# A change to a kernel

A Trainium2 kernel in raw Bass. Each change is traced through the code before it is run; then its result is given, and at the end why.

## The inputs

From the reference program:

~~~python
D_MODEL = 2048
BATCH = 1
SEQ = 256
DEPTH = 1
HEAD_DIM = 128
N_HEADS_DIFF = 6
N_HEADS_MOBA = 4
N_HEADS_DIL = 6
N_SELF_HEADS = N_HEADS_DIFF + N_HEADS_MOBA + N_HEADS_DIL
W_DIFF = N_HEADS_DIFF * HEAD_DIM
W_MOBA = N_HEADS_MOBA * HEAD_DIM
W_DIL = N_HEADS_DIL * HEAD_DIM
MIX_WIDTH = W_DIFF + W_MOBA + W_DIL
DIFF_QK_DIM = HEAD_DIM // 2
Q_BLOCK = 128
MOBA_BLOCK = 256
MOBA_TOPK = 3
MOBA_Q_CHUNK = 64
DIL_PAIRS = ((128, 1), (512, 4), (2048, 16))
DIL_BLOCK = 128
N_BUCKETS = 32
REL_MAX_DIST = 2048
N_MEM = 256
N_MEM_HEADS = 4
MEM_WIDTH = N_MEM_HEADS * HEAD_DIM
D_FF = 5632
CONV_WIDTH = 3
NORM_EPS = 1e-6
NEG_INF = -1e30
MIX_WIDTH_2 = D_MODEL
NSA_HEADS = 8
NSA_KV_HEADS = 2
HEAD_DIM_2 = MIX_WIDTH_2 // 2 // NSA_HEADS
NSA_WIDTH = NSA_HEADS * HEAD_DIM_2
GQA_GROUP = NSA_HEADS // NSA_KV_HEADS
KV_WIDTH = NSA_KV_HEADS * HEAD_DIM_2
ROPE_DIM = HEAD_DIM_2 // 4
ROPE_THETA = 500000.0
CMP_LEN = 32
CMP_STRIDE = 16
CMP_HIDDEN = 2 * HEAD_DIM_2
SEL_LEN = 64
def setup_inputs(seed=0):
    out = dict(first_inputs(seed))
    for name, value in second_inputs(seed + 1).items():
        if name != "x":
            out[name + "_2"] = value
    return out
def setup_inputs(seed=0):
    import zlib
    import numpy as np
    out = dict(_drawn_inputs(seed))
    spreads = {}
    factors = {'g_mix': 2.874,
     'diff_subln': 4.049,
     'g_cross': 8.0,
     'g_mem': 8.0,
     'g_ffn': 3.803,
     'conv_b': 8.0,
     'ff1_pre_g_2': 4.503,
     'ff1_post_g_2': 6.37,
     'mix_pre_g_2': 3.498,
     'mix_post_g_2': 13.6,
     'cmp_pos_k_2': 8.0,
     'nsa_gate_b_2': 50.085,
     'conv_b_2': 3.144,
     'rg_b_a_2': 54.164,
     'rg_b_i_2': 40.398,
     'attn_out_g_2': 27.918,
     'rec_out_g_2': 27.885,
     'ff2_pre_g_2': 22.925,
     'ff2_post_g_2': 37.391,
     'ple_pre_g_2': 34.612,
     'ple_post_g_2': 25.516,
     'cmp_pos_v_2': 6.571}
    for name, (base, spread) in spreads.items():
        noise = np.random.default_rng([zlib.crc32(name.encode()), seed]).standard_normal(out[name].shape)
        drawn = base * np.exp(spread * noise) if base else spread * noise
        out[name] = __import__('jax').numpy.asarray(drawn.astype(out[name].dtype))
    for name, factor in factors.items():
        out[name] = (out[name] * factor).astype(out[name].dtype)
    return out
~~~

## The kernel

This version passes the check below. Parts that the changes do not touch are left out, as marked.

~~~python
import math
from contextlib import ExitStack
import numpy as np
import concourse.bass as bass
from concourse import mybir
F32 = mybir.dt.float32
F32R = mybir.dt.float32r
I32 = mybir.dt.int32
ALU = mybir.AluOpType
ACT = mybir.ActivationFunctionType
AX_X = mybir.AxisListType.X
P = 128
# ... lines 13 to 19 left out
LEAD = 4
# ... lines 21 to 38 left out
PHASES = [("w_in", 5, 8), ("w_in_b", 7, 8), ("w_out", 4, 8), ("w_ck", 1, 8), ("w_cq", 1, 8), ("w_cv", 1, 8), ("w_co", 4, 2),
# ... lines 40 to 42 left out
PH = {}
_u = _c = 0
for _name, _cbs, _upc in PHASES:
    PH[_name] = dict(name=_name, u0=_u, c0=_c, cbs=_cbs, upc=_upc)
    _u += 84 if _name == "nsa" else _cbs * _upc
    _c += _cbs
# ... lines 49 to 55 stand in the diff
LAG = [3 if h < 6 else 2 for h in HEADS]
OUT_AT = [h if h < 6 else ([42, 43, 6, 7][h - 6] if h < 10 else 36 + h - 10) for h in range(16)]
def place_of(step, after):
# ... lines 59 to 62 left out
def stage_units():
    late = [("w", e, 512 * cb, u) for e, cb in ((1, 3), (2, 4), (3, 1)) for u in range(8)]
    cmp = [("c", c, u) for c in (1, 0) for u in range(8)]
    rec = [("w", 5 + j, 2584 + 512 * j, (u + 4 * (j == 3)) % 8) for j in range(4) for u in range(8)]
    units = [("w", 0, 0, u) for u in range(8)]
# ... lines 68 to 81 stand in the diff
RG_BANKS = [2, 3, 7, 2, 3, 7, 2, 3]
XC_LO = [8, 9, 10, 11, 14, 15, 18, 19]
OUT_GROUPS = [(0, 4), (4, 8), (8, 12), (12, 14), (14, 16)]
# ... lines 85 to 115 left out
class Chain:
# ... lines 117 to 121 left out
    def wait(self):
        self.eng.wait_ge(self.sem, self.n + self.reg)
    def __call__(self, ins):
        self.tick(ins)
        self.wait()
    def enter(self, i, per):
        self.first, self.per, self.reg = self.n, per, i * per
# ... lines 129 to 131 left out
def run_blocks(eng, ph, block, chain=None, per=0, peel=0):
# ... lines 133 to 147 left out
def program(nc, a, out):
    with ExitStack() as ctx:
# ... lines 150 to 166 left out
        OPR = sb("OPR", "op", [P, DC, 2, T], F32R)
        OPF = sb("OPF", "op", [P, 8192])
        HR = sb("HR", "h", [P, FC, 2, T], F32R)
        HF = sb("HF", "h", [P, FC * 512])
# ... lines 171 to 174 left out
        S = sb("S", "s", [P, 2688])
# ... lines 176 to 179 left out
        SM = sb("SM", "sm", [P, 64])
        acc = ctx.enter_context(nc.psum_tensor("acc", [P, 8, 512], F32))
# ... lines 182 to 185 left out
        hi_done, lo_done, units_used = sem("hi_done"), sem("lo_done"), sem("units_used")
        t1_full, acc_free = sem("t1_full"), sem("acc_free")
        xs_hi, xs_lo = sem("xs_hi"), sem("xs_lo")
# ... lines 189 to 191 left out
        tab_loaded, lam_loaded, mem_loaded = sem("tab_loaded"), sem("lam_loaded"), sem("mem_loaded")
# ... lines 193 to 195 left out
        var_ready, rstd_ready = sem("var_ready"), sem("rstd_ready")
# ... lines 197 to 200 left out
        rt_ps, rt_sb, rt_out, bias_loaded = sem("rt_ps"), sem("rt_sb"), sem("rt_out"), sem("bias_loaded")
# ... lines 202 to 226 left out
        r_sig, r_h, y_done = sem("r_sig"), sem("r_h"), sem("y_done")
# ... lines 228 to 259 left out
        NORMS = ["mix", "mem", "cross", "ffn", "final", "ff1_pre", "ff1_post", "mix_pre",
                 "attn", "rec", "mix_post", "ff2_pre", "ff2_post", "ple_pre", "ple_post"]
        N = {n: i for i, n in enumerate(NORMS)}
# ... lines 263 to 272 left out
        XS = {}
# ... lines 274 to 341 left out
        def _(sp):
# ... lines 343 to 392 left out
            for s, unit in enumerate(STAGE):
# ... lines 394 to 399 left out
                elif unit[0] == "g":
# ... lines 401 to 416 left out
            for n, (first, last) in enumerate(OUT_GROUPS):
                sp.wait_ge(out_done, n + 1)
                sp.dma_start(out.rearrange("(c p) t -> p c t", p=P)[:, first:last, :], X[:, first:last, :])\
# ... lines 420 to 422 left out
        def _(pe):
            def stat(name, src, bank=7, wait=True):
                pe.wait_ge(colsum_ready, N[name] + 1)
                pe.wait_ge(ones_set, 3)
                pe.matmul(acc[:, bank, 0:T], ones[:, :], src, start=True, stop=True).then_inc(stat_ready, 1)
                if wait:
                    pe.wait_ge(var_ready, N[name] + 1)
            colsum = S[:, 1024:1280]
# ... lines 431 to 434 left out
            def post_stat(name):
                pe.wait_ge(colsum_ready, N[name] + 1)
                pe.wait_ge(acc_free, last_of(PH[UNDER[name]]))
                pe.matmul(acc[:, post_bank(name), 0:T], ones[:, :], colsum, start=True, stop=False)
# ... lines 439 to 448 left out
                pe.wait_ge(var_ready, N[name] + 1)
            def late_stat(norm, ph):
                pe.wait_ge(acc_free, ph["c0"] + (2 if ph["name"] in PAIRED else 0 if ph["name"] == "ple_gb" else 1))
                pe.wait_ge(colsum_ready, N[norm] + 1)
                pe.wait_ge(ones_set, 3)
                pe.matmul(acc[:, stat_bank(ph), 0:T], ones[:, :], colsum, start=True, stop=True).then_inc(stat_ready, 1)
            def gemm(name, opr, ready, tiles=4, norm=None, after=None, cross=False, half=None):
# ... lines 456 to 458 left out
                late = 0 if name == "ple_gb" else 2 if name in PAIRED else 1
                def block(c, i):
                    paired = name in PAIRED and isinstance(i, int) and c == 0
                    if name in PAIRED and isinstance(i, int) and c == 1:
                        return
# ... lines 464 to 478 stand in the diff
                        for k in range(chunks):
                            if half is not None and v == 0 and paired:
                                pe.wait_ge(xs_lo, half + k + 1)
                            x = opr(chunks * u + k)
                            last = u == ph["upc"] - 1 and k == chunks - 1
                            first = u == 0 and k == 0
                            for t in range(tiles):
# ... lines 486 to 489 left out
                                mm = pe.matmul(acc[:, b + t, 0:T], wl[:, s, col:col + P], x[:, 0, :],
                                               start=False, stop=last and t % 2 == 0)
                                if t % 2 == 1 and not first:
# ... lines 493 to 502 stand in the diff
                    if after:
                        after(c)
# ... lines 505 to 512 stand in the diff
                s = n % SLOTS
                pe.wait_ge(lo_done, n + 1)
                for k in range(2):
                    for t in range(4):
# ... lines 517 to 521 left out
                        mm = pe.matmul(dst, w_lo, ks[k][:, 0, :], start=False, stop=last and k == 1,
                                       skip_group_check=True)
                mm.then_inc(units_used, 1)
# ... lines 525 to 554 left out
            def values(p):
                pe.wait_ge(a_pt, p + 1)
                pe.wait_ge(v_nat, p + 1)
                if p >= 7:
                    pe.wait_ge(xs_lo, XS["attn1"] + 3 + p - 6)
                elif p >= 1:
# ... lines 561 to 580 left out
            for s in range(56):
                g, u = PH["w_in_b"]["c0"] + s // 8, s % 8
                if u == 0:
                    pe.wait_ge(acc_free, g - 1)
                unit(PH["w_in_b"]["u0"] + s, g, [OPR[:, 2 * u + k, :, :] for k in range(2)], u == 0, u == 7)
# ... lines 586 to 599 stand in the diff
            Pm = [S[:, 512 * h:512 * (h + 1)] for h in range(4)]
            PTm = [HF[:, 8192 + 512 * h:8192 + 512 * (h + 1)] for h in range(4)]
            def v_unit(n, u):
# ... lines 603 to 612 left out
                mm.then_inc(units_used, 1)
# ... lines 614 to 631 left out
            def m_values(h):
                pe.wait_ge(m_pt, h + 1)
                if h >= 2:
                    pe.wait_ge(xs_lo, XS["catt"] + h - 1)
# ... lines 636 to 640 left out
            for u in range(8):
                v_unit(PH["w_cv"]["u0"] + u, u)
                if u == 0:
                    pe.wait_ge(rstd_ready, N["mem"] + 1)
# ... lines 645 to 647 left out
                if u - 3 in M_SCORES:
                    m_turn(M_SCORES.index(u - 3))
                if u in M_SCORES:
                    m_scores(M_SCORES.index(u))
# ... lines 652 to 656 left out
            gemm("w_co", lambda k: OPR[:, 4 + k, :, :], lambda u: pe.wait_ge(xs_lo, XS["catt"] + 2 * (u + 1)))
            def from_hidden(f):
                return (lambda k: HR[:, k, :, :]), (lambda u: pe.wait_ge(hid_lo, 11 * f + u // 2 + 1))
            gemm("up", *from_op(XS["ffn"]), half=XS["ffn"], norm="ffn")
            gemm("down", *from_hidden(0))
            post_stat("final")
            gemm("ff1_up", *from_op(XS["ff1"]), half=XS["ff1"], norm="ff1_pre")
# ... lines 664 to 666 left out
            n0, g0 = PH["nsa"]["u0"], PH["nsa"]["c0"]
# ... lines 668 to 671 left out
            def gate_unit(n, g, u):
                s = n % SLOTS
                pe.wait_ge(lo_done, n + 1)
                for k in range(8):
                    x, first, last = OPR[:, 8 * u + k, :, :], u == 0 and k == 0, u == 1 and k == 7
# ... lines 677 to 680 left out
                mm.then_inc(units_used, 1)
            def cmp_unit(n, c, u):
# ... lines 683 to 694 left out
                mm.then_inc(units_used, 1)
            def gate_pairs(n, r):
# ... lines 697 to 699 left out
                for j in range(4):
# ... lines 701 to 704 left out
                    if q >= 3:
                        pe.wait_ge(r_sig, q - 2)
# ... lines 707 to 715 left out
                mm.then_inc(units_used, 1)
# ... lines 717 to 809 left out
            for s, item in enumerate(STAGE):
                n = n0 + s
                if item[0] == "w":
                    _, e, _, u = item
                    first, last = u == (4 if e == 8 else 0), u == (3 if e == 8 else 7)
                    if first:
                        pe.wait_ge(acc_free, g0 + e - 1)
                    unit(n, g0 + e, [OPR[:, 2 * u + k, :, :] for k in range(2)], first, last)
                elif item[0] == "c":
                    cmp_unit(n, item[1], item[2])
                elif item[0] == "g":
# ... lines 821 to 827 left out
                if s == 2:
                    pe.wait_ge(var_ready, N["mix_pre"] + 1)
                rope(s)
                if s in (25, 38):
                    turn_values((25, 38).index(s))
# ... lines 833 to 840 left out
                if s - 4 in NSTART:
                    n_values(NSTART.index(s - 4))
                if s - 3 in NSTART:
# ... lines 844 to 849 stand in the diff
                    pe.wait_ge(acc_free, PH["wo_a"]["c0"] + c - 1)
                pe.wait_ge(xs_lo, XS["nsa"] + 2 * u + 2)
                unit(PH["wo_a"]["u0"] + n, PH["wo_a"]["c0"] + c, [OPR[:, 8 + 2 * u + k, :, :] for k in range(2)],
                     u == 0, u == 3)
                if n == 2:
                    stat("attn", colsum, wait=False)
            for n in range(16):
# ... lines 857 to 859 left out
                pe.wait_ge(xs_lo, XS["nsa"] + 8 + 2 * u + 2)
                unit(PH["wo_r"]["u0"] + n, PH["wo_r"]["c0"] + c, [OPR[:, 2 * u + k, :, :] for k in range(2)],
                     u == 0, u == 3)
                if n == 2:
                    pe.wait_ge(var_ready, N["attn"] + 1)
                    stat("rec", colsum, wait=False)
            pe.wait_ge(var_ready, N["rec"] + 1)
            post_stat("mix_post")
            gemm("ff2_up", *from_op(XS["ff2"]), half=XS["ff2"], norm="ff2_pre")
            gemm("ff2_down", *from_hidden(2))
            post_stat("ff2_post")
            from_p = (lambda k: HR[:, 8 + k, :, :]), (lambda u: pe.wait_ge(xs_lo, XS["p"] + 1))
            gemm("ple_gate", *from_op(XS["ple"]), half=XS["ple"])
            gemm("ple_p", *from_p)
            gemm("ple_gb", *from_op(XS["ple"]), norm="ple_pre")
# ... lines 875 to 877 left out
        def _(act):
            act.dma_start(vec[:, :], a["vec"]).then_inc(vec_loaded, 16)
            act.dma_start(SM[0:24, 56:57], a["gate_b"]).then_inc(gb_loaded, 16)
            act.dma_start(ident[:, :], a["cst"][:, 0:P]).then_inc(cst_loaded, 16)
            act.dma_start(HF[0:32, 0:16], a["table"]).then_inc(tab_loaded, 16)
            act.dma_start(HF[0:32, 512:1024], a["onehot"]).then_inc(tab_loaded, 16)
            act.dma_start(HF[0:16, 1024:1536], a["diag"]).then_inc(tab_loaded, 16)
            act.dma_start(T2[:, 0, :], a["lam"].rearrange("a n -> (a n)").partition_broadcast(P))\
               .then_inc(lam_loaded, 16)
            def split(u, i, upc=0):
                s = u % SLOTS
                act.wait_ge(raw_full[s], i * (2 * upc * 16 // SLOTS) + 16 * (u // SLOTS + 1))
                if u >= SLOTS:
                    act.wait_ge(units_used, i * (2 * upc) + (u - SLOTS + 1))
                act.activation(wh[:, s, :], raw[:, s, :], ACT.Copy).then_inc(hi_done, 1)
            def splits(ph, c, i, first=0, end=None):
                for u in range(first, ph["upc"] if end is None else end):
                    n = ph["u0"] + c * ph["upc"] + u + LEAD
                    if n < UNITS:
                        split(n, i, ph["upc"])
            def take(ph, c, i, tiles=4, used=None):
                g = ph["c0"] + c
                if used is None:
                    act.wait_ge(units_used, i * (2 * ph["upc"]) + (ph["u0"] + (c + 1) * ph["upc"]))
                else:
                    act.wait_ge(units_used, used)
# ... lines 904 to 919 left out
            def take_halves(ph, name):
                g = last_of(ph)
                b = bank_of(g)
                act.wait_ge(units_used, ph["u0"] + ph["cbs"] * ph["upc"])
# ... lines 924 to 926 left out
            def post_squares(name):
                src, done, count = last_quarter(name)
                act.wait_ge(colsum_ready, N[name] + 1)
# ... lines 930 to 959 left out
            def std(name, width=D, bank=7, factor=1.0):
                act.wait_ge(stat_ready, N[name] + 1)
                act.wait_ge(ones_set, 3)
                act.activation(S[:, 2304:2304 + T], acc[:, bank, 0:T], ACT.Sqrt, scale=1.0 / (width * factor * factor),
                               bias=SM[:, 60:61] if factor == 1.0 else SM[:, 61:62]).then_inc(var_ready, 1)
            def prep(src, gain, dst, norm=None, ph=None, sq=None, start=0):
                paired = ph and ph["name"] in PAIRED
# ... lines 967 to 1002 left out
            act.activation(SM[:, LAMS + 2:LAMS + 4], SM[:, LAMS:LAMS + 2], ACT.Exp).then_inc(lam_exp, 1)
# ... lines 1004 to 1010 left out
            gemm("w_in", bias_tiles, norm="mix")
# ... lines 1012 to 1023 left out
            def exps(m):
# ... lines 1025 to 1030 left out
                act.activation(P_sb[m % 2][:, 256:384], S_sb[m % 2][:, 256:384], ACT.Exp,
                               bias=SM[:, NMX + i + 1:NMX + i + 2],
                               accum_out=SM[:, SUM + i + 1:SUM + i + 2]).then_inc(a_p, 1)
# ... lines 1034 to 1074 left out
            for s in range(STEPS):
                split(PH["w_in_b"]["u0"] + s + LEAD, 0)
                attention(s)
                if s == 58:
                    act.wait_ge(a_o, 12)
                    act.dma_start(HF[:, MEMF:MEMF + 4096].rearrange("p (c t) -> p c t", t=T),
                                  a["mem"].rearrange("(c p) t -> p c t", p=P)).then_inc(mem_loaded, 16)
# ... lines 1082 to 1086 left out
                if s == 81:
                    std("mem")
            act.wait_ge(units_used, PH["w_ck"]["u0"])
            prep(lambda c: X[:, c, :], "g_cross", lambda c: HR[:, c, 0, :], "cross", PH["w_ck"], "cross")
            take(PH["w_ck"], 0, 0)
            splits(PH["w_cq"], 0, 0, 0, 4)
            std("cross", bank=(bank_of(PH["w_cq"]["c0"]) + 4) % 8 + 3)
            splits(PH["w_cq"], 0, 0, 4)
# ... lines 1095 to 1097 left out
            def m_exp(h):
                act.wait_ge(m_mx, h + 1)
                i = 2 * (h % 4)
                act.activation(Pm[h][:, 0:T], acc[:, h % 2, 0:T], ACT.Exp, scale=SCALE,
                               bias=SM[:, NMX + i:NMX + i + 1], accum_out=SM[:, SUM + i:SUM + i + 1])
                act.activation(Pm[h][:, T:2 * T], acc[:, h % 2, T:2 * T], ACT.Exp, scale=SCALE,
# ... lines 1104 to 1110 stand in the diff
                    h = M_SCORES.index(u - 3)
                    act.wait_ge(m_tp, h + 1)
                    act.activation(PTm[h], acc[:, 2 + h % 2, :], ACT.Copy).then_inc(m_pt, 1)
            act.wait_ge(units_used, PH["w_co"]["u0"])
            act.wait_ge(m_col, 1)
            act.activation(HF[:, MV + 512:MV + 1024], acc[:, 5, :], ACT.Copy, scale=SM[:, 59:60]).then_inc(m_vnat, 1)
# ... lines 1117 to 1130 stand in the diff
            SIL = S[:, 1024:2048].rearrange("p (c t) -> p c t", t=T)
            def ff_up(name, f, conv, norm):
                ph = PH[name]
# ... lines 1134 to 1155 left out
                def pair(j, i):
                    n = 11 * f + j + 1
                    splits(ph, 2 * j, i, 3 if j == 1 else 0)
                    take(ph, 2 * j, i)
                    if conv:
                        splits(ph, 2 * j + 1, i, 0, 1)
                    silu(j, i, G, n, lambda: splits(ph, 2 * j + 1, i, 1, 3))
                    splits(ph, 2 * j + 1, i, 3 if conv else 0)
# ... lines 1164 to 1181 left out
            split(PH["nsa"]["u0"] + LEAD, 0)
            std("mix_pre", bank=stat_bank(PH["in_c"]))
            n0, g0 = PH["nsa"]["u0"], PH["nsa"]["c0"]
            ptt = HF[:, NPT:NPT + 768].rearrange("p (b n) -> p b n", b=2)
            SEG = [(384, 399), (399, 414), (0, P), (P, 3 * P), (416, 416 + P), (416 + P, 416 + 3 * P)]
            def n_exp(h):
# ... lines 1188 to 1190 left out
                for i, (lo, hi) in enumerate(SEG):
                    e = act.activation(nsa_e[h % 2][:, lo:hi], nsa_s[h % 2][:, lo:hi], ACT.Exp,
                                       bias=SM[:, 8 * (h % 2) + i:8 * (h % 2) + i + 1],
                                       accum_out=SM[:, NSUM[h % 2] + i:NSUM[h % 2] + i + 1])
# ... lines 1195 to 1205 left out
            def gate_sigmoids(r, pairs):
                for j in pairs:
                    q = 4 * r + j
# ... lines 1209 to 1215 stand in the diff
                                           bias=v("rg_b_i_2" if r else "rg_b_a_2", h))
                    e.then_inc(r_sig, 1)
            def attn_hi(c):
                act.wait_ge(n_of, c + 1)
# ... lines 1220 to 1227 stand in the diff
                    act.wait_ge(proj_out, 8)
                    for j, w in enumerate((a["cmp_k_w2_2"], a["cmp_v_w2_2"])):
                        act.dma_start(W2[j].rearrange("p (j n) -> p j n", j=2),
# ... lines 1231 to 1236 left out
                if s == 3:
                    act.wait_ge(sp_e, 1)
                    act.activation(SM[:, SPC[1]:SPC[1] + 8], SM[:, SPC[0]:SPC[0] + 8], ACT.Exp, scale=-1.0)\
# ... lines 1240 to 1242 left out
                if s in (26, 46):
                    c = 1 if s == 26 else 0
                    act.wait_ge(units_used, n0 + s + 1)
                    act.activation(CHID[c], acc[0:30, 4 + c, 0:T], ACT.Gelu_apprx_tanh).then_inc(c_gelu, 1)
                if s == 49:
                    act.wait_ge(gb_loaded, 16)
                    act.wait_ge(acc_free, g0 + 5)
                    act.activation(HFc[0:24, ZG, :], HFc[0:24, ZG, :], ACT.Sigmoid,
                                   bias=SM[0:24, 56:57]).then_inc(gt_sig, 1)
                if s - 4 in NSTART:
                    n_out(NSTART.index(s - 4))
                if s - 3 in NSTART:
                    n_copy(NSTART.index(s - 3))
                if s in NSTART:
                    n_exp(NSTART.index(s))
# ... lines 1258 to 1261 left out
                                       scale=v("conv_w_2", 24 + k), bias=v("conv_b_2", k)).then_inc(r_c0, 1)
                if s - 1 in TAPS:
                    k = TAPS[s - 1]
# ... lines 1265 to 1272 stand in the diff
                    attn_hi(2 * (s - 80) + 1)
            def rec_hi(c):
                act.activation(OPR[:, c, 0, :], XC[:, c, :], ACT.Copy, scale=v("rec_out_g_2", c)).then_inc(xs_hi, 1)
            ph = PH["wo_a"]
            for n in range(16):
                split(ph["u0"] + n + LEAD, 0)
                if n == 2:
                    act.wait_ge(r_la, 1)
                    act.wait_ge(units_used, n0 + 84)
# ... lines 1282 to 1300 left out
            for n in range(16):
                if n < 15:
                    split(ph["u0"] + n + LEAD, 0)
                if n == 2:
                    std("rec", 1024)
# ... lines 1306 to 1317 left out
            def sigmoid(c):
                act.wait_ge(pg_pre, c + 1)
                act.activation(HFc[:, 4 * c:4 * c + 4, :], HFc[:, 4 * c:4 * c + 4, :], ACT.Sigmoid).then_inc(pg_sig, 1)
# ... lines 1321 to 1327 left out
            for c in range(3):
                splits(gp, c, 0)
                take(gp, c, 0)
            splits(gb, 0, 0, 0, 1)
            std("ple_pre", bank=stat_bank(gb))
            splits(gb, 0, 0, 1, 2)
            sigmoid(0)
            splits(gb, 0, 0, 2, 3)
# ... lines 1336 to 1353 left out
        def _(dve):
# ... lines 1355 to 1357 left out
            def split(u, i, upc=0):
                s = u % SLOTS
                dve.wait_ge(hi_done, i * (2 * upc) + (u + 1))
                dve.tensor_tensor(wl[:, s, :], raw[:, s, :], wh[:, s, :].bitcast(F32), ALU.subtract)\
                   .then_inc(lo_done, 1)
            def splits(ph, c, i, first=0, end=None):
                for u in range(first, ph["upc"] if end is None else end):
                    n = ph["u0"] + c * ph["upc"] + u + LEAD
                    if n < UNITS:
                        split(n, i, ph["upc"])
# ... lines 1368 to 1387 left out
            def gemm(name, evac, norm=None, post=None):
                ph = PH[name]
                def block(c, i):
# ... lines 1391 to 1395 left out
                    else:
                        if post and c == 3:
                            last = ph["upc"] - 1
# ... lines 1399 to 1402 left out
                        else:
                            late = 2 if name in PAIRED else 1
# ... lines 1405 to 1473 left out
            def rstd(name, dst=RSTD):
                n = N[name]
                dve.wait_ge(var_ready, n + 1)
# ... lines 1477 to 1487 left out
            def prep(first, src, gain, dst, ph=None, update=None, sq=None, start=0):
                paired = ph and ph["name"] in PAIRED
                for c in range(start, DC):
# ... lines 1491 to 1500 left out
                    dve.scalar_tensor_tensor(dst[:, c, 1, :], src(c), v(gain, c), dst[:, c, 0, :].bitcast(F32),
                                             ALU.mult, ALU.subtract).then_inc(xs_lo, 1)
# ... lines 1503 to 1519 left out
            def post_norm(y, first, gain, done, before=0):
                def update(g, one=None):
# ... lines 1522 to 1533 left out
                    chain.wait()
# ... lines 1535 to 1537 left out
            dve.memset(SM[:, 60:61], EPS).then_inc(ones_set, 1)
            dve.memset(SM[:, 61:62], 4.0 * EPS).then_inc(ones_set, 1)
            dve.memset(ones[:, :], 1.0).then_inc(ones_set, 1)
            dve.wait_ge(vec_loaded, 16)
            for u in range(DC // 2):
                if u % 2 == 0:
                    dve.wait_ge(x_in[u // 2], 16)
                for c in (2 * u, 2 * u + 1):
                    dve.wait_ge(xs_hi, XS["mix"] + c + 1)
                    dve.scalar_tensor_tensor(OPR[:, c, 1, :], X[:, c, :], v("g_mix", c), OPR[:, c, 0, :].bitcast(F32),
                                             ALU.mult, ALU.subtract).then_inc(xs_lo, 1)
                split(u, 0)
            dve.wait_ge(rt_ps, 1)
            dve.wait_ge(tab_loaded, 48)
# ... lines 1552 to 1561 left out
            dve.tensor_reduce(SM[:, LAMS:LAMS + 2], prod, AX_X, ALU.add).then_inc(lam_sum, 1)
# ... lines 1563 to 1568 left out
            def add_bias(m):
# ... lines 1570 to 1578 left out
                dve.tensor_reduce(SM[:, i + 1:i + 2], s[:, 256:384], AX_X, ALU.max, negate=True)\
# ... lines 1580 to 1585 left out
            def normalize(p):
                if p >= 1:
                    dve.wait_ge(a_tp, p)
                for n, m in enumerate(maps_of[p]):
                    dve.wait_ge(a_p, m + 1)
                    i = 2 * (m % 4)
                    r = SM[:, RZ + i:RZ + i + 2]
                    chain(dve.reciprocal(r, SM[:, SUM + i:SUM + i + 2]))
# ... lines 1594 to 1599 left out
                    else:
                        chain(dve.tensor_scalar(r, r, SM[:, NEGLAM:NEGLAM + 1], None, ALU.mult))
# ... lines 1602 to 1606 left out
            def o_lo(p):
                if p >= 6:
                    at = OUT_AT[HEADS[p]]
                    dve.wait_ge(xs_hi, XS["attn1"] + 3 + p - 5)
                    dve.tensor_tensor(HR[:, at, 1, :], acc[:, 7, 0:T][:, ::-1],
                                      HR[:, at, 0, :].bitcast(F32), ALU.subtract).then_inc(xs_lo, 1)
            def sub_norm(step):
# ... lines 1614 to 1618 left out
                for j in range(3):
# ... lines 1620 to 1629 left out
                    if step == 33 + 3 * j:
                        dve.wait_ge(xs_hi, XS["attn1"] + j + 1)
                        dve.tensor_tensor(HR[:, 2 * j:2 * j + 2, 1, :], sq.rearrange("p (c t) -> p c t", t=T),
                                          HR[:, 2 * j:2 * j + 2, 0, :].bitcast(F32), ALU.subtract).then_inc(xs_lo, 1)
            def evac_in(e):
                g, cb = PH["w_in_b"]["c0"] + e, LATE_COLS[e]
                dve.wait_ge(units_used, PH["w_in_b"]["u0"] + 8 * e + 8)
                dve.tensor_tensor(HFc[:, 4 * cb:4 * cb + 4, :], shared_tiles(g), bc(RSTD[:, :], 4), ALU.mult)\
                   .then_inc(acc_free, 1)
            def evac_out(c, s):
                dve.wait_ge(units_used, PH["w_out"]["u0"] + s + 1)
                x = X[:, 4 * c:4 * c + 4, :]
                dve.tensor_tensor(x, shared_tiles(PH["w_out"]["c0"] + c), x, ALU.add).then_inc(acc_free, 1)
# ... lines 1643 to 1650 stand in the diff
                p = place_of(s, lambda p: 0)
                if p is not None:
                    add_bias(maps_of[p][0])
                split(PH["w_in_b"]["u0"] + s + LEAD, 0)
# ... lines 1655 to 1663 left out
                if 72 <= s < 80:
                    for k in (2 * (s - 72), 2 * (s - 72) + 1):
                        dve.wait_ge(xs_hi, XS["mem"] + k + 1)
                        dve.scalar_tensor_tensor(OPR[:, k, 1, :], HF[:, MEMF + k * T:MEMF + (k + 1) * T], v("g_mem", k),
                                                 OPR[:, k, 0, :].bitcast(F32), ALU.mult, ALU.subtract).then_inc(xs_lo, 1)
                if s == 79:
                    fold("mem")
                if s == 81:
                    rstd("mem", RSTDM)
            prep(XS["cross"], lambda c: X[:, c, :], "g_cross", HR, PH["w_ck"], sq="cross")
# ... lines 1674 to 1676 left out
            splits(PH["w_cq"], 0, 0, 0, 4)
            rstd("cross")
            splits(PH["w_cq"], 0, 0, 4)
            scaled(MQ, RSTD, 6)(PH["w_cq"], 0, 0)
            Pm = [S[:, 512 * h:512 * (h + 1)] for h in range(4)]
            def m_max(h):
                dve.wait_ge(m_s, h + 1)
                i = NMX + 2 * h
                chain(dve.tensor_reduce(SM[:, i:i + 2], acc[:, h % 2, :].rearrange("p (t k) -> p t k", t=2), AX_X,
                                        ALU.max, negate=True))
                dve.tensor_scalar(SM[:, i:i + 2], SM[:, i:i + 2], SCALE, None, ALU.mult).then_inc(m_mx, 1)
            def m_normalize(h):
                dve.wait_ge(m_p, h + 1)
                r = SM[:, RZ + 2 * h:RZ + 2 * h + 2]
                chain(dve.reciprocal(r, SM[:, SUM + 2 * h:SUM + 2 * h + 2]))
                chain.tick(dve.tensor_scalar(Pm[h][:, 0:T], Pm[h][:, 0:T], r[:, 0:1], None, ALU.mult))
                dve.tensor_scalar(Pm[h][:, T:2 * T], Pm[h][:, T:2 * T], r[:, 1:2], None, ALU.mult).then_inc(m_pn, 1)
            for u in range(8):
                if u == 1:
                    dve.wait_ge(m_ctp, 1)
                    dve.tensor_copy(SM[:, 58:60], acc[:, 6, 0:T].rearrange("p (t n) -> p t n", t=2)[:, :, 0])\
                       .then_inc(m_col, 1)
                if u - 2 in M_SCORES:
# ... lines 1700 to 1706 stand in the diff
            for h in range(4):
# ... lines 1708 to 1722 stand in the diff
            def ff_up(name, f, conv, norm):
                ph = PH[name]
                def taps(j, i, gate, n, between):
# ... lines 1726 to 1732 left out
                    chain.wait()
# ... lines 1734 to 1754 left out
                def pair(j, i):
                    n = 11 * f + j + 1
                    splits(ph, 2 * j, i, 3 if j == 1 else 0)
# ... lines 1758 to 1760 left out
                    if conv:
                        splits(ph, 2 * j + 1, i, 0, 1)
                        taps(j, i, G, n, lambda: splits(ph, 2 * j + 1, i, 1, 2))
                    splits(ph, 2 * j + 1, i, 2 if conv else 0)
# ... lines 1765 to 1797 left out
            n0, g0 = PH["nsa"]["u0"], PH["nsa"]["c0"]
# ... lines 1799 to 1871 left out
            def n_max(h):
# ... lines 1873 to 1877 left out
                chain.wait()
# ... lines 1879 to 1906 left out
            def evac_stage(e, step):
                dve.wait_ge(units_used, n0 + step + 1)
# ... lines 1909 to 1911 left out
            def attn_lo(c):
                dve.wait_ge(xs_hi, XS["nsa"] + c + 1)
                dve.scalar_tensor_tensor(OPR[:, 8 + c, 1, :], HFc[:, OF + c, :], v("attn_out_g_2", c),
                                         OPR[:, 8 + c, 0, :].bitcast(F32), ALU.mult, ALU.subtract)\
                   .then_inc(xs_lo, 1)
            dve.memset(CBRT[:, :, 960:CBW].bitcast(F32), 0.0).then_inc(cb_zero, 1)
            dve.wait_ge(proj_out, 8)
            for s in range(84):
# ... lines 1920 to 1924 left out
                if s - 1 in NSTART:
                    n_weights(NSTART.index(s - 1))
                if s in NSTART:
                    n_max(NSTART.index(s))
                if s > 0:
                    split(n0 + s + LEAD, 0)
# ... lines 1931 to 1936 left out
                if s - 1 in TURNS_OF_ROPE:
                    rotate(*TURNS_OF_ROPE[s - 1])
# ... lines 1939 to 1944 left out
                if s in (26, 39):
                    b = (26, 39).index(s)
# ... lines 1947 to 1961 left out
                    tap(k, 3).then_inc(r_xc, 1)
                if s - 2 in TAPS:
# ... lines 1964 to 1976 stand in the diff
                    attn_lo(2 * (s - 81) + 1)
            def recurrence(n):
# ... lines 1979 to 1987 left out
                if n == 10:
                    chain.wait()
# ... lines 1990 to 1999 left out
            for n in range(16):
                if n in (5, 7, 11, 15):
                    c = (5, 7, 11, 15).index(n)
                    dve.wait_ge(units_used, ph["u0"] + 4 * c + 4)
# ... lines 2004 to 2008 left out
                split(ph["u0"] + n + LEAD, 0)
# ... lines 2010 to 2015 left out
                if n >= 12:
                    for c in (2 * (n - 12), 2 * (n - 12) + 1):
                        dve.wait_ge(xs_hi, XS["nsa"] + 8 + c + 1)
                        dve.scalar_tensor_tensor(OPR[:, c, 1, :], XC[:, c, :], v("rec_out_g_2", c),
                                                 OPR[:, c, 0, :].bitcast(F32), ALU.mult, ALU.subtract)\
                           .then_inc(xs_lo, 1)
            fold("rec", HFc[:, OF + 12:OF + 16, :])
# ... lines 2023 to 2033 left out
            for n in range(16):
                if n == 13:
                    early_fold("mix_post")
                if n % 4 == 3:
                    c = n // 4
                    dve.wait_ge(units_used, ph["u0"] + n + 1)
# ... lines 2040 to 2059 left out
            dve.wait_ge(xs_hi, XS["p"] + 1)
            dve.tensor_tensor(HR[:, 8:10, 1, :], HF[:, 12288:12800].rearrange("p (c t) -> p c t", t=T),
                              HR[:, 8:10, 0, :].bitcast(F32), ALU.subtract).then_inc(xs_lo, 1)
# ... lines 2063 to 2108 left out
            for n, (first, last) in enumerate(OUT_GROUPS):
# ... lines 2110 to 2114 left out
                dve.tensor_tensor(X[:, first:last, :], X[:, first:last, :], T2[:, 0:k, :], ALU.add).then_inc(out_done, 1)
        @block.gpsimd
        def _(gp):
# ... lines 2118 to 2120 left out
            def squares(name, groups, ready, first, step=1):
                n = N[name]
                if n >= 1:
                    gp.wait_ge(var_ready, n)
# ... lines 2125 to 2138 left out
            gp.wait_ge(xs_lo, XS["attn1"] + 13)
# ... lines 2140 to 2143 left out
            gp.wait_ge(r_sig, 8)
# ... lines 2145 to 2177 left out
~~~

## The check

Each version is built for the chip and then run in the instruction-level simulator with its race detector on. The run must end, and the outputs must be finite and agree with the reference within bounds. A version can fail by a data race, a semaphore race, a deadlock, NaN or inf, wrong values, a read of memory that it has not written, or a refusal by the build. The simulator fills memory that was never written with NaN and refuses most reads of bytes that still belong to an earlier tile.

## Change 1, to the kernel above

~~~diff
--- before.py
+++ after.py
@@ -49,7 +49,7 @@
 UNITS = _u
 LATE_COLS = [7, 8, 9, 10, 11, 5, 6]
 OUT_UNITS = ([(0, r) for r in (0, 1, 2, 5, 6, 7)] + [(1, r) for r in (0, 1, 2, 5, 6, 7)]
-             + [(0, 3), (0, 4), (1, 3), (1, 4)] + [(2, r) for r in range(8)] + [(3, r) for r in range(8)])
+             + [(0, 3), (1, 3), (0, 4), (1, 4)] + [(2, r) for r in range(8)] + [(3, r) for r in range(8)])
 STEPS = 56 + 32
 HEADS = [0, 1, 2, 3, 4, 5, 10, 11, 12, 13, 14, 15, 6, 7, 8, 9]
 START = [1, 5, 9, 13, 17, 21, 41, 43, 46, 48, 51, 53, 57, 59, 62, 64]
@@ -68,14 +68,14 @@
     for i in range(8):
         units += [late[3 * i], cmp[2 * i], late[3 * i + 1], cmp[2 * i + 1], late[3 * i + 2]]
     units += [("g", 0), ("g", 1)]
-    return units + rec[:25] + [("r", 0), rec[25], ("r", 1)] + rec[26:]
+    return units + rec[:29] + [("r", 0), rec[29], ("r", 1)] + rec[30:]
 STAGE = stage_units()
 M_SCORES = [1, 2, 3, 4]
 PAIRED = ["up", "ff1_up", "ff2_up", "ple_gate"]
 STAGE_DST = [0, 12, 16, 4, 20, 21, 25, 29, 33]
 STAGE_END = {7: 0, 20: 1, 33: 2, 47: 3, 49: 4, 57: 5, 65: 6, 73: 7, 83: 8}
 assert all(STAGE[k][0] in "wg" and (STAGE[k][0] == "g" or STAGE[k][1] == e) for k, e in STAGE_END.items())
-TURNS_OF_ROPE = {3: (0, 8, 6), 10: (1, 0, 7), 12: (2, 2, 6), 23: (3, 12, 7), 36: (4, 16, 6), 53: (5, 4, 7), 55: (6, 6, 7)}
+TURNS_OF_ROPE = {3: (0, 8, 6), 10: (1, 0, 7), 12: (2, 2, 6), 23: (3, 12, 7), 36: (4, 16, 6), 53: (5, 4, 7), 56: (6, 6, 7)}
 NSTART = [50, 54, 58, 62, 66, 70, 74, 78]
 CONV0 = {58: (0, 1), 59: (2, 3), 66: (4, 5), 67: (6, 7)}
 TAPS = {60: 0, 61: 1, 62: 2, 63: 3, 68: 4, 69: 5, 70: 6, 71: 7}
@@ -464,15 +464,15 @@
                     g = ph["c0"] + c
                     if g == 1:
                         pe.wait_ge(rt_sb, 1)
-                    if paired:
-                        pe.wait_ge(acc_free, g)
-                    elif g >= 2:
+                    if g >= 2:
                         pe.wait_ge(acc_free, i * 2 + (g - 1))
                     for v in range(2 * ph["upc"] if paired else ph["upc"]):
                         b = bank_of(g + v % 2) if paired else bank_of(g)
                         u = v // 2 if paired else v
                         n = ph["u0"] + c * ph["upc"] + v
                         s = n % SLOTS
+                        if paired and v == 1:
+                            pe.wait_ge(acc_free, g)
                         if half is None or v > 0 or not paired:
                             ready(u)
                         pe.wait_ge(lo_done, i * (2 * ph["upc"]) + (n + 1))
@@ -493,10 +493,14 @@
                                     mm = pe.matmul(acc[:, b + t, :], wh[:, s, col:col + P], x,
                                                    start=False, stop=last)
                         mm.then_inc(units_used, 1)
+                        if g == 0 and u == 3:
+                            pe.wait_ge(tab_loaded, 48)
+                            pe.matmul(acc[0:16, 2, :], HF[0:32, 0:16], HF[0:32, 512:1024], start=True, stop=True)\
+                              .then_inc(rt_ps, 1)
                         if cross and u == 3:
                             pe.wait_ge(acc_free, ph["c0"])
                             stat("cross", colsum, bank=(bank_of(ph["c0"]) + 4) % 8 + 3, wait=False)
-                        if norm and isinstance(i, int) and c == late and u == 1:
+                        if norm and isinstance(i, int) and c == late and u == (2 if name == "w_in" else 1):
                             late_stat(norm, ph)
                     if norm and isinstance(i, int) and c == late:
                         pe.wait_ge(var_ready, N[norm] + 1)
@@ -505,8 +509,6 @@
                 run_blocks(pe, ph, block, peel=2 if after or name in PAIRED else 1 if norm else 0)
             def from_op(first, per_unit=2):
                 return (lambda k: OPR[:, k, :, :]), (lambda u: pe.wait_ge(xs_lo, first + per_unit * (u + 1)))
-            pe.wait_ge(tab_loaded, 48)
-            pe.matmul(acc[0:16, 2, :], HF[0:32, 0:16], HF[0:32, 512:1024], start=True, stop=True).then_inc(rt_ps, 1)
             gemm("w_in", *from_op(XS["mix"]), norm="mix")
             pe.wait_ge(cst_loaded, 16)
             def unit(n, g, ks, first, last):
@@ -586,14 +588,15 @@
                 attention(s)
             for s, (c, r) in enumerate(OUT_UNITS):
                 g = PH["w_out"]["c0"] + c
-                first, last = s in (0, 6, 16, 24), s in (13, 15, 23, 31)
+                first, last = s in (0, 6, 16, 24), s in (14, 15, 23, 31)
                 if first:
                     pe.wait_ge(acc_free, g - 1)
-                pe.wait_ge(xs_lo, XS["attn1"] + (13 if r in (3, 4) else 9 if r >= 5 else 3))
+                pe.wait_ge(xs_lo, XS["attn1"] + (13 if r == 4 else 11 if r == 3 else 9 if r >= 5 else 3))
                 unit(PH["w_out"]["u0"] + s, g, [HR[:, OUT_AT[2 * r + k], :, :] for k in range(2)], first, last)
                 attention(56 + s)
                 if s == 25:
-                    stat("mem", colsum)
+                    stat("mem", colsum, wait=False)
+            pe.wait_ge(var_ready, N["mem"] + 1)
             gemm("w_ck", lambda k: OPR[:, k, :, :], lambda u: pe.wait_ge(xs_lo, XS["mem"] + 16))
             gemm("w_cq", lambda k: HR[:, k, :, :], lambda u: pe.wait_ge(xs_lo, XS["cross"] + 2 * (u + 1)), cross=True)
             mv = HF[:, MV:MV + 1024].rearrange("p (t h d) -> p h t d", t=2, h=4)
@@ -844,6 +847,7 @@
                     n_turn(NSTART.index(s - 3))
                 if s in NSTART:
                     n_scores(NSTART.index(s))
+            pe.wait_ge(r_sig, 8)
             for n in range(16):
                 c, u = n // 4, n % 4
                 if u == 0:
@@ -1104,7 +1108,8 @@
                                bias=SM[:, NMX + i + 1:NMX + i + 2],
                                accum_out=SM[:, SUM + i + 1:SUM + i + 2]).then_inc(m_p, 1)
             for u in range(8):
-                split(PH["w_cv"]["u0"] + u + LEAD, 0)
+                if u < 7:
+                    split(PH["w_cv"]["u0"] + u + LEAD, 0)
                 if u in M_SCORES:
                     m_exp(M_SCORES.index(u))
                 if u - 3 in M_SCORES:
@@ -1117,14 +1122,16 @@
             for h in range(4):
                 act.wait_ge(m_o, h + 1)
                 act.activation(OPR[:, 4 + h, 0, :], acc[:, 6 + h % 2, 0:T], ACT.Copy).then_inc(xs_hi, 1)
+            split(PH["w_cv"]["u0"] + 7 + LEAD, 0)
             ph = PH["w_co"]
             for c in range(4):
-                splits(ph, c, 0)
+                splits(ph, c, 0, 0, 1 if c == 3 else 2)
                 if c >= 2:
                     act.wait_ge(ssq_src, SRC["ffn"] + 1)
                     for k in (2 * c - 4, 2 * c - 3):
                         act.activation(OPR[:, k, 0, :], X[:, k, :], ACT.Copy, scale=v("g_ffn", k)).then_inc(xs_hi, 1)
                 take(ph, c, 0)
+            splits(ph, 3, 0, 1)
             square("ffn", 0)
             prep(lambda c: X[:, c, :], "g_ffn", lambda c: OPR[:, c, 0, :], "ffn", PH["up"], "ffn", start=4)
             G = S[:, 0:1024].rearrange("p (c t) -> p c t", t=T)
@@ -1209,7 +1216,7 @@
                     if j < 3:
                         act.wait_ge(r_ps, 3 * r + j + 1)
                     else:
-                        act.wait_ge(units_used, n0 + (76, 78)[r])
+                        act.wait_ge(units_used, n0 + (80, 82)[r])
                     for t in range(2):
                         h = 2 * j + t
                         e = act.activation((IX if r else LA)[:, h, :], acc[:, RG_BANKS[q], t * T:(t + 1) * T], ACT.Sigmoid,
@@ -1220,8 +1227,10 @@
                 act.activation(OPR[:, 8 + c, 0, :], HFc[:, OF + c, :], ACT.Copy, scale=v("attn_out_g_2", c))\
                    .then_inc(xs_hi, 1)
             for s in range(84):
-                if s in (75, 77):
-                    gate_sigmoids((75, 77).index(s), (0, 1, 2))
+                if s == 79:
+                    act.activation(SM[:, 62:63], SM[:, 60:61], ACT.Sigmoid)
+                if s in (79, 81):
+                    gate_sigmoids((79, 81).index(s), (0, 1, 2))
                 if s > 0:
                     split(n0 + s + LEAD, 0)
                 if s == 2:
@@ -1265,8 +1274,8 @@
                     act.wait_ge(r_xc, k + 1)
                     act.wait_ge(rope_done, 7)
                     act.activation(XCH[k], XC[:, k, :], ACT.Copy).then_inc(xc_hi, 1)
-                if s in (75, 77):
-                    gate_sigmoids((75, 77).index(s), (3,))
+                if s in (79, 81):
+                    gate_sigmoids((79, 81).index(s), (3,))
                 if s >= 80:
                     act.wait_ge(units_used, n0 + 80)
                     attn_hi(2 * (s - 80))
@@ -1643,8 +1652,8 @@
             for s in range(STEPS):
                 if s < 56 and s % 8 == 7:
                     evac_in(s // 8)
-                if s - 56 in (13, 15, 23, 31):
-                    evac_out((13, 15, 23, 31).index(s - 56), s - 56)
+                if s - 56 in (14, 15, 23, 31):
+                    evac_out((14, 15, 23, 31).index(s - 56), s - 56)
                 p = place_of(s, lambda p: LAG[p] - 1)
                 if p is not None:
                     normalize(p)
@@ -1700,7 +1709,8 @@
                     m_normalize(M_SCORES.index(u - 2))
                 if u in M_SCORES:
                     m_max(M_SCORES.index(u))
-                split(PH["w_cv"]["u0"] + u + LEAD, 0)
+                if u < 7:
+                    split(PH["w_cv"]["u0"] + u + LEAD, 0)
             dve.wait_ge(units_used, PH["w_co"]["u0"])
             dve.wait_ge(m_col, 1)
             dve.tensor_scalar(HF[:, MV:MV + 512], acc[:, 4, :], SM[:, 58:59], None, ALU.mult).then_inc(acc_free, 1)
@@ -1708,15 +1718,17 @@
                 dve.wait_ge(xs_hi, XS["catt"] + h + 1)
                 dve.tensor_tensor(OPR[:, 4 + h, 1, :], acc[:, 6 + h % 2, 0:T], OPR[:, 4 + h, 0, :].bitcast(F32),
                                   ALU.subtract).then_inc(xs_lo, 1)
+            split(PH["w_cv"]["u0"] + 7 + LEAD, 0)
             ph = PH["w_co"]
             for c in range(4):
-                splits(ph, c, 0)
+                splits(ph, c, 0, 0, 1 if c == 3 else 2)
                 if c >= 2:
                     for k in (2 * c - 4, 2 * c - 3):
                         dve.wait_ge(xs_hi, XS["ffn"] + k + 1)
                         dve.scalar_tensor_tensor(OPR[:, k, 1, :], X[:, k, :], v("g_ffn", k), OPR[:, k, 0, :].bitcast(F32),
                                                  ALU.mult, ALU.subtract).then_inc(xs_lo, 1)
                 residual("ffn")(ph, c, 0)
+            splits(ph, 3, 0, 1)
             prep_x(XS["ffn"], "g_ffn", PH["up"], "ffn", start=4)
             G = S[:, 0:1024].rearrange("p (c t) -> p c t", t=T)
             SIL = S[:, 1024:2048].rearrange("p (c t) -> p c t", t=T)
@@ -1964,13 +1976,13 @@
                     k = TAPS[s - 2]
                     dve.wait_ge(xc_hi, k + 1)
                     dve.tensor_tensor(XCL[k], XC[:, k, :], XCH[k].bitcast(F32), ALU.subtract).then_inc(xc_lo, 1)
-                if s in (80, 82):
+                if s in (82, 83):
                     dve.wait_ge(r_sig, 4)
-                    for c in range(2 * (s - 80), 2 * (s - 80) + 4):
+                    for c in range(4 * (s - 82), 4 * (s - 82) + 4):
                         ins = dve.tensor_scalar(LA[:, c, :], LA[:, c, :], s_[:, c:c + 1], None, ALU.mult)
                         if c < 7:
                             chain.tick(ins)
-                    if s == 82:
+                    if s == 83:
                         ins.then_inc(r_la, 1)
                 if s >= 81:
                     attn_lo(2 * (s - 81))
~~~

### Trace

1. The diff, in order.
 - OUT_UNITS swaps entries 13 and 14.
 - STAGE moves ("r",0) and ("r",1) from 75/77 to 79/81.
 - Rope turn 6 moves from step 55 to 56 (bank 7).
 - Paired gemms split their `acc_free` wait.
 - The table matmul (bank 2, `rt_ps`) moves after unit 3 of group 0, and the w_in late stat moves to u==2.
 - w_out gets new last flags and `xs_lo` targets, and the "mem" stat waits later.
 - PE gains a wait on `r_sig` 8.
 - One w_cv split and one w_co split move later on ACT and DVE.
 - Gate sigmoids move to 79/81, with a dummy Sigmoid into SM[:,62:63].
 - evac_out moves to 14/15, and the LA scaling to 82/83.

2. OUT_UNITS. Entries 12..15 are (0,3),(1,3),(0,4),(1,4). Column 0 owns 0..5, 12, 14 and column 1 owns 6..11, 13, 15. The last flags 14, 15, 23, 31 agree. DVE evacuates column 0 at 14, waiting on units_used u0+15, which includes unit 14. Column 2 starts at 16 and waits acc_free g-1 = c0+1, which that evacuation gives. Splits reach unit 17 before DVE step 14. The SP addressing of these units is left out.

3. Is `XS["attn1"]+11` enough for r==3? It reads heads 6 and 7, at p=12 and 13 in HEADS. `o_lo(p)` is increment 3+p-5: 10 and 11. Heads 8 and 9 give 12 and 13, used for r==4. The new waits are never stronger than the old 13 at s=12, so they add no cycle.

4. STAGE by index: 8+40+2 = 50 is the first rec. rec[:29] fills 50..78, r0 is 79, rec[29] 80, r1 81, rec[30] 82, rec[31] 83. Ends 57, 65, 73, 83 are rec 7, 15, 23, 31, with e 5, 6, 7, 8. Units_used after r0 is n0+80 and after r1 n0+82, as the ACT waits say.

5. Does `attn_hi` overwrite OPR chunks 8..15 too early? It waits units_used n0+80. Chunks 8..15 serve u 4..7, that is rec[24..27], now at 74..77. rec[28..31] read chunks 0..7 only. The overwrite stays behind the reads.

6. Gate banks are [2,3,7,2,3,7,2,3]. q=3 waits r_sig 1, q=4 waits 2, q=7 waits 5. Each is the sigmoid of q-3, which held that bank. Against the last head (NSTART 78) the gates fall at +1 and +3; the old ones fell at +1 and +3 after 74, so the interleaving with scores and turns is reproduced. Group e=8 is open from 74 in both. After the loop, wo_a could reach bank 3 while ACT reads q=7; `pe.wait_ge(r_sig, 8)` closes that.

7. Cycle test at 79: ACT waits r_ps 1..3, and PE step 79 needs lo_done n0+80, while both split loops have passed n0+82. At 81 the need is n0+82, again already split. ACT reaches q=7's sigmoid in its step 81, before PE needs anything from ACT steps 82 and 83, so PE's final wait is met.

8. LA scaling: c = 4*(s-82).. gives 0..3 and 4..7. `r_sig` 4 means all four LA pairs are written. c=7 falls at 83, where `ins.then_inc(r_la, 1)` sits; ACT's n==2 wait follows. Seven chain ticks as before.

9. The dummy Sigmoid reads SM 60 (memset before ones_set 3) and writes column 62, inside width 64. Printed fixed users are 56, 58..61. The named offsets (NEGLAM, SPC, RZ) are left out, so an overlap cannot be tested.

10. Rope turn 6 at 56, rotate on DVE at 57. Turn 5 at 53 already preceded n_turn at 53 and n_values at 54, closer than 56 to 57 and 58. The q chunks 6 and 7 serve later heads; ACT's XCH copies wait `rope_done` 7 explicitly. The guards at CONV0 step 58 are left out.

11. Paired wait, for up, ff1_up and ple_gate: v=0 writes bank_of(g), last held by g-2; `acc_free >= g-1` frees it. v=1 writes bank_of(g+1), last held by g-1; `acc_free >= g` frees it. For ff1_up, ff2_up and ple_gate, post_stat already waits for the last group and then for var_ready. For up, unit 0 may overlap w_co's last evacuation, which reads the other set; it needs xs_lo ffn+1, +2, produced at c==2.

12. Table matmul inside group 0: does bank 2 belong to the open group? Only `if g == 1: pe.wait_ge(rt_sb, 1)` protects bank 2, so group 1 has banks 0..3; the old order, with the result pending while group 0 ran, is only sound if group 0 has 4..7. start=True clears bits of its own bank alone, by the Trainium skill's PSUM page. DVE waits rt_ps after splitting units 0..7, and PE needs 0..3 to get there. Group 0's evacuation follows unit 7, after this matmul in PE order, so the table bytes in HF are not overwritten early.

13. Could the matmul repeat in a register loop? A w_in loop body with c=0 would have g=0 and skip its acc_free wait, so the passing code cannot run w_in that way. Late stat at u==2 is unit 10; the splits before the w_in gemm reach unit 11. No stall.

14. "mem" stat without wait: group 3 opens at 24 and its units 26..31 run while ACT reads bank 7. The stat's start=True at 25 would have destroyed group 3 if it used bank 7, so it does not. The var_ready wait stands before w_ck.

15. Split moves. w_co units 0..2 are split in the w_cv loop, unit 3 after catt; then 4,5 / 6,7 / 8,9 / 10, and finally 11. take(3) needs only w_co units up to 7. PE's o matmuls need no weight split, and its first w_co units find 0..2 ready. ACT and DVE keep identical order, so hi_done and lo_done keep their counts.

16. Every count agrees. The riskiest new access is the bank 2 matmul in the middle of group 0, closed by the bank inference from the g==1 wait; next are gate banks against wo_a, closed by r_sig 8. What remains are unseen guards (column 62, conv at 58). The forecast is a pass.

Verdict before the run: it passes the check (chance of passing: 83 in 100).

### Result

The version passed the check. It also gave the right result on a Trainium2 chip.

## Why change 1 passed

A near version failed with a data race:

~~~text
PsumBankConflict: PSUM bank conflict (core 0): PE WRITE(acc) and the earlier Activation READ(acc) both use PSUM bank 3, partitions 0-31, and nothing orders them: the earlier instruction is Activation instruction #1309 and engine PE is only synchronized with Activation instructions through #1307.
Prior Instruction I-18107 : ACT Activation out=[dt.float32@HF_56_set+16976:[[22528, 128], [1, 256]]] in=[dt.float32@acc_set+1792:[[4096, 128], [1, 256]], dt.float32@vec_57_set+376:[[529, 128], [1, 1]], 1, 0] func=ActivationFunctionType.Sigmoid  update:S[r_sig]++1
[cut]
~~~

From that version to this one:

~~~diff
--- before.py
+++ after.py
@@ -848,4 +848,5 @@
                 if s in NSTART:
                     n_scores(NSTART.index(s))
+            pe.wait_ge(r_sig, 8)
             for n in range(16):
                 c, u = n // 4, n % 4
~~~

The weak point is bank 3 when `wo_a` begins. `RG_BANKS` ends in 3, so gate q=7 leaves its result there and ACT's last sigmoid reads it. Before the change ("r", 1) stood at step 77. `wo_a` unit 0 waits for `XS["nsa"] + 2`, which DVE gives only after ACT's `attn_hi` of step 80, later than that sigmoid on ACT's FIFO queue.

The change moves ("r", 1) to 81. The `xs_lo` and `lo_done` waits of unit 0 now reach back no further than ACT's split in step 81, and q=7's sigmoid stands later in step 81, after `n_copy(7)`. `pe.wait_ge(r_sig, 8)` restores the order: each gate increments `r_sig` once, so 8 includes q=7.

The near version lacks only that line. Its message names a PE write and an ACT Sigmoid read at acc+1792, which is 3*512+256, the second half of bank 3, updating `r_sig`. PE is synchronized through #1307 and the read is #1309. The pair is likely q=7, t=1 against the first `wo_a` matmuls; #1307 is likely `n_copy(7)`. The rule is the message's, and the Trainium skill's PSUM page agrees: two engines may not use one bank and quadrant at once.

The trace in hindsight. The forecast was right. Step 6 decided it: it placed q=7 in bank 3, saw that `wo_a` could reach it while ACT reads, and closed it with `r_sig` 8. It did not say which wait had covered q=7 when the gate stood at 77. Steps 11 and 12 inferred bank sets from waits, since `bank_of` is left out, and step 14 from the stat's start=True; steps 9 and 10 left column 62 and the guards at step 58 open. The pass, in the simulator and on the chip, shows no fault from these.

To carry over. When a PSUM read is moved later on its engine, find the semaphore that used to order it before the bank's next writer, and check whether the increment behind that wait still comes after the read.
